# A change to a kernel

A Trainium2 kernel in Tile. Each change is traced through the code before it is run; then its result is given, and at the end why.

## The inputs

From the reference program:

~~~python
D_MODEL = 1024
BATCH = 1
SEQ = 256
DEPTH = 2
N_HEADS = 16
HEAD_DIM = 64
ATTN_DIM = N_HEADS * HEAD_DIM
ROT_DIM = HEAD_DIM // 4
ROPE_THETA = 500000.0
D_FF = 2816
FFN_RESIDUAL_WEIGHT = 0.5
N_A_LAYERS = DEPTH // 2
N_B_LAYERS = DEPTH - N_A_LAYERS
DILATION_PAIRS = ((128, 1), (512, 4), (2048, 16))
MOBA_BLOCK = 256
MOBA_TOPK = 3
MOBA_Q_CHUNK = 32
RMS_EPS = 1e-6
kernel_name = 'hybrid_dilated_moba_yoco'
_drawn_inputs = setup_inputs
def setup_inputs(seed: int = 0) -> dict:
    key = jax.random.key(seed)
    ks = jax.random.split(key, 18)
    f32 = jnp.float32
    def w(k, shape, fan_in):
        return jax.random.normal(k, shape, f32) * (fan_in ** -0.5)
    def gain(k, shape):
        return 1.0 + 0.02 * jax.random.normal(k, shape, f32)
    return {
        'x': jax.random.normal(ks[0], (BATCH, SEQ, D_MODEL), f32),
        'ffn1_norm': gain(ks[1], (DEPTH, D_MODEL)),
        'ffn1_w_gate': w(ks[2], (DEPTH, D_MODEL, D_FF), D_MODEL),
        'ffn1_w_up': w(ks[3], (DEPTH, D_MODEL, D_FF), D_MODEL),
        'ffn1_w_down': w(ks[4], (DEPTH, D_FF, D_MODEL), D_FF),
        'mix_norm': gain(ks[5], (DEPTH, D_MODEL)),
        'ffn2_norm': gain(ks[6], (DEPTH, D_MODEL)),
        'ffn2_w_gate': w(ks[7], (DEPTH, D_MODEL, D_FF), D_MODEL),
        'ffn2_w_up': w(ks[8], (DEPTH, D_MODEL, D_FF), D_MODEL),
        'ffn2_w_down': w(ks[9], (DEPTH, D_FF, D_MODEL), D_FF),
        'a_w_qkv': w(ks[10], (N_A_LAYERS, D_MODEL, 3 * ATTN_DIM), D_MODEL),
        'a_w_o': w(ks[11], (N_A_LAYERS, ATTN_DIM, D_MODEL), ATTN_DIM),
        'kv_norm': gain(ks[12], (D_MODEL,)),
        'kv_w': w(ks[13], (D_MODEL, 2 * ATTN_DIM), D_MODEL),
        'b_w_q': w(ks[14], (N_B_LAYERS, D_MODEL, ATTN_DIM), D_MODEL),
        'b_w_o': w(ks[15], (N_B_LAYERS, ATTN_DIM, D_MODEL), ATTN_DIM),
        'final_norm': gain(ks[16], (D_MODEL,)),
    }
def setup_inputs(seed=0):
    import zlib
    import numpy as np
    out = dict(_drawn_inputs(seed))
    spreads = {}
    factors = {'ffn1_norm': 4.464,
     'mix_norm': 6.527,
     'ffn2_norm': 5.076,
     'kv_norm': 8.0,
     'final_norm': 2.859}
    for name, (base, spread) in spreads.items():
        noise = np.random.default_rng([zlib.crc32(name.encode()), seed]).standard_normal(out[name].shape)
        drawn = base * np.exp(spread * noise) if base else spread * noise
        out[name] = __import__('jax').numpy.asarray(drawn.astype(out[name].dtype))
    for name, factor in factors.items():
        out[name] = (out[name] * factor).astype(out[name].dtype)
    return out
~~~

## The kernel

This version passes the check below.

~~~python
from contextlib import ExitStack
import numpy as np
import concourse.bass as bass
import concourse.tile as tile
from concourse import mybir
from concourse.masks import make_identity
from concourse._compat import with_exitstack
F32 = mybir.dt.float32
F32R = mybir.dt.float32r
AF = mybir.ActivationFunctionType
ALU = mybir.AluOpType
P = 128
S = 256
NT = S // P
D = 1024
KD = D // P
F = 2816
KF = F // P
H = 16
DH = 64
HG = 4
NG = H // HG
ROT = 16
HALF = ROT // 2
LEAD = 4
SEVEN = {"f11": {1: 1, 3: 3, 5: 5, 7: 7}}
for f in ("f10", "f20", "f21"):
    SEVEN[f] = {1: 1, 2: 2, 4: 4, 6: 6, 8: 10}
EPS = 1e-6
SCALE = DH ** -0.5
BIG = 1e30
GAINS = [("ffn1_norm", 0), ("mix_norm", 0), ("ffn2_norm", 0), ("kv_norm", None),
         ("ffn1_norm", 1), ("mix_norm", 1), ("ffn2_norm", 1)]
def shape_constants():
    inv = np.float32(500000.0) ** (-np.arange(HALF, dtype=np.float32) / np.float32(HALF))
    ang = np.arange(S, dtype=np.float32)[:, None] * inv.astype(np.float32)[None, :]
    cos, sin = np.cos(ang).astype(np.float32), np.sin(ang).astype(np.float32)
    rot = np.zeros((NT, P, 2, ROT), np.float32)
    for t in range(NT):
        c, s = cos[t * P:(t + 1) * P], sin[t * P:(t + 1) * P]
        rot[t, :, 0] = np.concatenate([c, c], axis=1)
        rot[t, :, 1] = np.concatenate([-s, s], axis=1)
    diff = np.arange(S)[:, None] - np.arange(S)[None, :]
    causal = diff >= 0
    count = np.zeros((S, S), np.float32)
    for window, dil in ((128, 1), (512, 4), (2048, 16)):
        count += causal & (diff <= window) & (diff % dil == 0)
    masks = np.zeros((2, P, 3 * P), np.float32)
    for i, c in enumerate((count, causal.astype(np.float32))):
        with np.errstate(divide="ignore"):
            m = np.where(c > 0, np.log(np.maximum(c, 1)) / SCALE, -BIG).astype(np.float32)
        masks[i, :, :P] = m[:P, :P]
        masks[i, :, P:] = m[P:]
    return rot, masks
@with_exitstack
def trunk(ctx: ExitStack, tc: tile.TileContext, a: dict, out: bass.AP):
    nc = tc.nc
    PS = bass.MemoryType.PSUM
    const = ctx.enter_context(tc.tile_pool(name="const", bufs=1))
    rawp = ctx.enter_context(tc.tile_pool(name="rawp", bufs=4))
    wp = ctx.enter_context(tc.tile_pool(name="wp", bufs=8))
    xp = ctx.enter_context(tc.tile_pool(name="xp", bufs=1))
    ap_ = ctx.enter_context(tc.tile_pool(name="ap", bufs=22))
    ep = ctx.enter_context(tc.tile_pool(name="ep", bufs=5))
    pp = ctx.enter_context(tc.tile_pool(name="pp", bufs=2))
    sp = ctx.enter_context(tc.tile_pool(name="sp", bufs=4))
    accp = ctx.enter_context(tc.tile_pool(name="accp", bufs=5, space=PS))
    trp = ctx.enter_context(tc.tile_pool(name="trp", bufs=3, space=PS))
    def atile(shape, dt=F32, name="a"):
        return ap_.tile(shape, dt, tag="a", name=name)
    def acc(name):
        return accp.tile([P, 512], F32, tag="acc", name=name)
    def flat(ap):
        return ap.rearrange("p c n -> p (c n)")
    def parts_of(hi, lo, src, scale=1.0, later=None):
        def rest():
            if isinstance(scale, float):
                nc.vector.tensor_sub(lo, src, hi.bitcast(F32))
            else:
                nc.vector.scalar_tensor_tensor(lo, src, scale, hi.bitcast(F32), op0=ALU.mult, op1=ALU.subtract)
        nc.scalar.activation(hi, src, AF.Copy, scale=scale)
        (later or (lambda call: call()))(rest)
    def etile(name, dt=F32):
        return ep.tile([P, S], dt, tag="e", name=name)
    def trt(name):
        return trp.tile([P, 512], F32, tag="tr", name=name)
    h = const.tile([P, NT, D], F32, name="h")
    gT = const.tile([P, len(GAINS) * KD], F32, name="gT")
    nc.scalar.dma_start(gT, a["gains"])
    BF16 = mybir.dt.bfloat16
    fill = const.tile([P, 512], BF16, name="fill")
    nc.vector.memset(fill, 1.0)
    busy = trt("busy")
    for i in range(8):
        nc.tensor.matmul(busy, fill[:, :P], fill, start=True, stop=True)
    ones = const.tile([P, P], F32, name="ones")
    nc.vector.memset(ones, 1.0)
    expo = const.tile([P, 1], F32, name="expo")
    nc.vector.memset(expo, -0.5)
    def table(func, after):
        scrap = sp.tile([P, 1], F32, tag="scrap", name="scrap")
        nc.scalar.activation(scrap, after, func, scale=0.0)
    table(AF.Silu, expo)
    ident = const.tile([P, P], F32, name="ident")
    make_identity(nc, ident)
    rot = const.tile([P, NT, 2, ROT], F32, name="rot")
    masks = const.tile([P, 2, 3 * P], F32, name="masks")
    def late_constants():
        nc.sync.dma_start(rot, a["rot"].rearrange("t p c n -> p t c n"))
        nc.sync.dma_start(masks, a["masks"].rearrange("i p n -> p i n"))
    def unit(name, k, n, srcs):
        raw = rawp.tile([P, k, n], F32, tag="raw", name=f"raw_{name}")
        for dst, src in srcs:
            nc.sync.dma_start(raw if dst is None else raw[:, :, dst], src)
        return pieces_of(name, raw, k, n)
    def pieces_of(name, raw, k, n):
        pieces = []
        for j in range(0, k, 1024 // n):
            kk = min(1024 // n, k - j)
            wh = wp.tile([P, kk, n], F32R, tag="wh", name=f"wh_{name}_{j}")
            wl = wp.tile([P, kk, n], F32R, tag="wl", name=f"wl_{name}_{j}")
            r = raw[:, j:j + kk, :]
            nc.scalar.activation(wh, r, AF.Copy)
            nc.vector.tensor_sub(wl, r, wh.bitcast(F32))
            for i in range(kk):
                pieces.append((wh[:, i, :], wl[:, i, :]))
        return pieces
    def rows(w, k0, k, c0, n):
        return w[k0 * P:(k0 + k) * P, c0:c0 + n].rearrange("(k p) n -> p k n", p=P)
    def product(accs, xh, xl, ws, first, last):
        for ac, (wh, wl) in zip(accs, ws):
            nc.tensor.matmul(ac, xh, wh, start=first, stop=False)
        for ac, (wh, wl) in zip(accs, ws):
            nc.tensor.matmul(ac, xh, wl, start=False, stop=False)
        for ac, (wh, wl) in zip(accs, ws):
            nc.tensor.matmul(ac, xl, wh, start=False, stop=last)
    def products_t(acs, wss, xs, first, last):
        for ac, ws in zip(acs, wss):
            for i, ((wh, wl), x) in enumerate(zip(ws, xs)):
                nc.tensor.matmul(ac, wh, flat(x), start=first and i == 0, stop=False)
        for ac, ws in zip(acs, wss):
            for i, ((wh, wl), x) in enumerate(zip(ws, xs)):
                nc.tensor.matmul(ac[:, :S], wl, x[:, 0, :], start=False, stop=last and i == len(ws) - 1)
    pairs = {}
    def gain(k, gi, name, src, tag="x"):
        if k % 2 == 0:
            pairs[tag] = xp.tile([P, 2, 2, S], F32R, tag=f"{tag}{k // 2}", name=f"x_{name}_{k}")
        x = pairs[tag][:, k % 2]
        g = gT[:, gi * KD + k:gi * KD + k + 1]
        parts_of(x[:, 0, :], x[:, 1, :], src, g)
        return x
    class Rows:
        def __init__(self, xs):
            self.xs = xs
        def __getitem__(self, t):
            return [tuple(x[:, i, t * P:(t + 1) * P] for i in range(2)) for x in self.xs]
    class Norm:
        def __init__(self, gi, name, also=None):
            self.gi, self.name, self.also = gi, name, also
            self.x, self.x2, self.col, self.row, self.late = [], [], None, None, []
        def scale(self, k, src):
            self.x.append(gain(k, self.gi, self.name, src))
        def finish(self):
            v = sp.tile([P, NT], F32, tag="var", name=f"v_{self.name}")
            nc.vector.scalar_tensor_tensor(v, self.sums[:, :, 0], EPS, self.sums[:, :, 1], op0=ALU.add, op1=ALU.add)
            r = sp.tile([P, NT], F32, tag="rms", name=f"c_{self.name}")
            nc.gpsimd.tensor_tensor(r, v, expo.to_broadcast([P, NT]), op=ALU.pow)
            half = sp.tile([P, NT], F32, tag="half", name=f"half_{self.name}")
            nc.vector.tensor_scalar_mul(half, r, 0.5)
            self.col = [r[:, t:t + 1] for t in range(NT)]
            self.half = [half[:, t:t + 1] for t in range(NT)]
        def spread(self, bank=trt):
            ps = bank(f"row_{self.name}")[:, :S]
            for t in range(NT):
                diag = ep.tile([P, P], F32, tag="e", name=f"diag_{self.name}_{t}")
                nc.vector.tensor_scalar_mul(diag, ident, self.col[t])
                nc.tensor.matmul(ps[:, t * P:(t + 1) * P], ones, diag, start=True, stop=True)
            self.row = sp.tile([P, S], F32, tag="row", name=f"r_{self.name}", bufs=1)
            nc.vector.tensor_copy(self.row, ps)
        def part(self, t, c):
            if not c and not t:
                self.sums = sp.tile([P, NT, 2], F32, tag="sums", name=f"sums_{self.name}")
            junk = atile([P, 512], name=f"sq_{self.name}_{t}{c}")
            nc.scalar.activation(junk, h[:, t, c * 512:(c + 1) * 512], AF.Square, scale=D ** -0.5,
                                 accum_out=self.sums[:, t, c:c + 1])
        def turn(self, c):
            trs = []
            for j in range(2):
                tr = trt(f"x_{self.name}_{c}{j}")
                for i in range(2):
                    k = 4 * c + 2 * j + i
                    for t in range(NT):
                        nc.tensor.transpose(tr[:, (2 * i + t) * P:(2 * i + t + 1) * P], h[:, t, k * P:(k + 1) * P], ident)
                    src = tr[:, i * S:(i + 1) * S]
                    self.scale(k, src)
                    if self.also is not None:
                        self.x2.append(gain(k, self.also, f"{self.name}2", src, "kx"))
        def last(self):
            if self.late is not None:
                self.turn(1)
                self.late = None
                self.finish()
        def done(self, t, c):
            self.part(t, c)
            if (t, c) == (0, 1):
                self.turn(0)
    class Agenda:
        def __init__(self):
            self.now, self.calls = 0.0, []
        def after(self, wait, call, *args):
            self.calls.append((self.now + wait, call, args))
            self.calls.sort(key=lambda c: c[0])
        def soon(self, call):
            self.after(0.7, call)
        def run_next(self):
            at, call, args = self.calls.pop(0)
            self.now = max(self.now, at)
            call(*args)
        def run(self, steps):
            for cost in steps:
                if cost is None:
                    self.run_next()
                    continue
                self.now += cost
                while self.calls and self.calls[0][0] <= self.now:
                    self.run_next()
    class Pieces:
        def __init__(self, specs):
            self.specs, self.raws, self.parts, self.rest = specs, [], [], []
        def load(self, u):
            while len(self.raws) <= min(u, len(self.specs) - 1):
                name, k, n, srcs = self.specs[len(self.raws)]
                raw = rawp.tile([P, k, n], F32, tag="raw", name=f"raw_{name}")
                for dst, src in srcs:
                    nc.sync.dma_start(raw if dst is None else raw[:, :, dst], src)
                self.raws.append(raw)
        def split(self, i):
            end = 2 * len(self.specs)
            while len(self.parts) <= min(i, end - 1):
                m = len(self.parts)
                u, j = divmod(m, 2)
                self.load(u + 2)
                name, k, n, _ = self.specs[u]
                k //= 2
                raw = self.raws[u][:, j * k:j * k + k]
                wh, wl = [wp.tile([P, k, n], F32R, tag=tag, name=f"{tag}_{name}_{j}") for tag in ("wh", "wl")]
                nc.scalar.activation(wh, raw, AF.Copy)
                self.parts.append([(wh[:, r, :], wl[:, r, :]) for r in range(k)])
                self.rest.append(lambda wl=wl, raw=raw, wh=wh: nc.vector.tensor_sub(wl, raw, wh.bitcast(F32)))
                while len(self.rest) > (m < end - 1):
                    self.rest.pop(0)()
        def __getitem__(self, i):
            self.split(i + LEAD)
            return self.parts[i]
    TURNED = [(0, 0, 0, 512), (1, 0, 0, 512), (0, 1, 0, 512), (1, 1, 0, 512)]
    STRAIGHT = [(0, 0, 0, 512), (0, 1, 0, 512), (1, 0, 0, 512), (1, 1, 0, 512)]
    def split(name, src, n):
        wh, wl = [wp.tile([P, n], F32R, tag=tag, name=f"{tag}_{name}") for tag in ("wh", "wl")]
        nc.scalar.activation(wh, src, AF.Copy)
        def rest():
            nc.vector.tensor_sub(wl, src, wh.bitcast(F32))
        return [(wh[:, i:i + 512], wl[:, i:i + 512]) for i in range(0, n, 512)], rest
    def weight_sums(name, j, raw, tag):
        both = [xp.tile([P, 2, 512], F32, tag=f"{tag}{2 * (j % 2) + i}", name=f"t_{name}_{i}") for i in range(2)]
        (t1, t3), (t2, t4) = [(b[:, 0], b[:, 1]) for b in both]
        nc.vector.tensor_sub(both[0], raw[:, :, 512:], raw[:, 0, :].rearrange("p (c n) -> p c n", n=512))
        nc.vector.tensor_sub(t2, raw[:, 1, 512:], t1)
        nc.vector.tensor_sub(t4, raw[:, 1, :512], t2)
        return both
    def pair_of_rows(name, w, u):
        raw = rawp.tile([P, 2, D], F32, tag="raw", name=f"raw_{name}_{u}")
        nc.sync.dma_start(raw, rows(w, 2 * u, 2, 0, D))
        return raw
    def sevenths(name, raw, both):
        (b11,), one = split(f"{name}_a", raw[:, 0, :512], 512)
        one()
        (b21, b22), two = split(f"{name}_b", raw[:, 1, :], 1024)
        two()
        (w1, w3), three = split(f"{name}_c", flat(both[0]), 1024)
        three()
        (w2, w4), four = split(f"{name}_d", flat(both[1]), 1024)
        four()
        return b11, b21, b22, w1, w3, w2, w4
    def down(name, w, blocks, sums, scale, segs, done, tail=4, halved=False, ready=(), inside={}):
        seven = SEVEN[name[:3]]
        order = [u for u in range(KF // 2) if u not in seven.values()]
        order = [seven[i] if i in seven else order.pop(0) for i in range(KF // 2)]
        accs = {(t, c): acc(f"dn_{name}_{t}_{c}") for t, c, _, _ in segs}
        p1, p5, p7 = [trt(f"dn_{name}_p{i}") for i in (1, 5, 7)]
        p6 = acc(f"dn_{name}_p6")
        held = []
        def lhs(k, t):
            return [blocks[k][:, i, t * P:(t + 1) * P] for i in range(2)]
        def cols(ws, c, o=0, n=512):
            return tuple(w[:, c * 512 + o:c * 512 + o + n] for w in ws)
        def close(t, c, ac, o=0):
            hc = h[:, t, c * 512 + o:c * 512 + o + ac.shape[1]]
            nc.vector.scalar_tensor_tensor(hc, ac, scale[t], hc, op0=ALU.mult, op1=ALU.add)
        def gather():
            close(0, 0, p1)
            u, v = [atile([P, 512], name=f"u_{name}_{i}") for i in range(2)]
            nc.scalar.activation(u, p1, AF.Copy)
            nc.vector.tensor_add(u, p6, u)
            close(0, 1, u)
            close(0, 1, p5)
            nc.vector.tensor_add(v, p7, u)
            close(1, 0, v)
            close(1, 1, v)
            close(1, 1, p5)
        for i, u in enumerate(order):
            if i in inside:
                inside[i]()
            if i in seven:
                j = list(seven).index(i)
                raw = pair_of_rows(name, w, u)
                both = ready[j] if j < len(ready) else weight_sums(f"{name}_{u}", j, raw, "x" if name[:3] == "f11" else "kx")
                b11, b21, b22, w1, w3, w2, w4 = sevenths(f"{name}_{u}", raw, both)
                a11, a12, a22 = lhs(2 * u, 0), lhs(2 * u + 1, 0), lhs(2 * u + 1, 1)
                s1, s2, s3, s4 = [[sums[j][:, i, n] for i in range(2)] for n in range(4)]
                first, last = j == 0, j == len(seven) - 1
                for ac, x, b, mine in ((p1, a11, b11, True), (accs[0, 0], a12, b21, False), (accs[0, 1], s4, b22, False),
                                       (p5, s1, w1, True), (p7, s3, w3, True), (p6, s2, w2, True), (accs[1, 0], a22, w4, False)):
                    product([ac], *x, [b], first and mine, last and mine)
                if last:
                    gather()
                continue
            for n, ws in enumerate(unit(f"{name}_{u}", 2, D, [(None, rows(w, 2 * u, 2, 0, D))])):
                k = 2 * i + n
                if k < KF - tail:
                    for t in range(NT):
                        ends = halved and t == 1 and k == 2 * max(set(range((KF - tail) // 2)) - set(seven)) + 1
                        for cs in ([0], [1]) if ends else ([0, 1],):
                            product([accs[t, c] for c in cs], *lhs(2 * u + n, t), [cols(ws, c) for c in cs], k == 0, ends and cs == [1])
                else:
                    held.append((2 * u + n, ws, k == KF - tail, k == KF - 1))
        if halved:
            close(1, 1, accs[1, 1])
        for t, c, _, _ in segs:
            split_ = halved and (t, c) == (1, 1)
            for o, n in ((0, 256), (256, 256)) if split_ else ((0, 512),):
                ac = trt(f"dn_{name}_{t}_{c}_{o}")[:, :n] if split_ else accs[t, c]
                for k, ws, head, end in held:
                    product([ac], *lhs(k, t), [cols(ws, c, o, n)], split_ and head, end)
                close(t, c, ac, o)
                done(t, c, o, n)
    def joined(ac, name):
        s = etile(f"j_{name}")
        nc.scalar.activation(s, ac[:, S:], AF.Copy)
        nc.vector.tensor_add(s, ac[:, :S], s)
        return s
    def ffn_blocks(name, wg, wu, wd, norm, opening=False):
        blocks, ready = [], []
        seven = SEVEN[name]
        pairs = list(seven.values())
        def both(f, pair):
            acs = [acc(f"{name}_{n}{f}") for n in "gu"]
            cols = slice(f % 2 * P, (f % 2 + 1) * P)
            products_t(acs, [[(wh[:, cols], wl[:, cols]) for wh, wl in w] for w in pair], norm.x, True, True)
            return acs
        def join(f, gate, up):
            return f, joined(gate, f"{name}_g{f}"), joined(up, f"{name}_u{f}")
        def close(f, g, u):
            nc.vector.tensor_mul(g, g, norm.row)
            nc.scalar.activation(g, g, AF.Silu)
            nc.vector.tensor_mul(g, g, u)
            x = atile([P, 2, S], F32R, name=f"act_{name}_{f}")
            parts_of(x[:, 0], x[:, 1], g)
            blocks.append(x)
            gs.append(g)
            if f % 2 and f // 2 in pairs[:4]:
                add_up(f // 2, *gs[-2:])
        def add_up(u, g0, g1):
            s = pp.tile([P, 4, P], F32, tag="pT", name=f"s_{name}_{u}")
            a11, a21, a12, a22 = [g[:, t * P:(t + 1) * P] for g in (g0, g1) for t in range(NT)]
            nc.vector.tensor_add(s[:, 0], a21, a22)
            nc.vector.tensor_sub(s[:, 1], s[:, 0], a11)
            nc.vector.tensor_sub(s[:, 2], a11, a21)
            nc.vector.tensor_sub(s[:, 3], a12, s[:, 1])
            if len(sums) < 4:
                x = ap_.tile([P, 2, 4, P], F32R, tag=f"qk{'hl'[len(sums) % 2]}", name=f"sums_{name}_{u}", bufs=2)
            else:
                x = xp.tile([P, 2, 4, P], F32R, tag="x0", name=f"sums_{name}_{u}")
            parts_of(x[:, 0], x[:, 1], s)
            sums.append(x)
        done, gs, sums = [], [], []
        def close_all():
            if done and norm.row is None:
                norm.spread()
            for args in done:
                close(*join(*args))
            done.clear()
        def open_four():
            fs = range(4)
            acs = [[(trt if i > 2 or (i == 2 and n == "u") else acc)(f"{name}_{n}{i}") for n in "gu"] for i in fs]
            xT = [xp.tile([P, 2, S], F32, tag=f"kx{i}", name=f"xT_{i}") for i in range(4)]
            raws = [[rawp.tile([P, 4, 512], F32, tag="raw", name=f"raw_{n}{i}") for n in "gu"] for i in range(2)]
            steps = [(0, 1), (1, 1), (2, 2), (4, 2), (6, 2)]
            for k, kk in steps:
                for queue, dst, src in ((nc.sync, xT[k // 2][:, k % 2:k % 2 + kk], a["xT"][:, k:k + kk, :]),
                                        (nc.sync, raws[k // 4][0][:, k % 4:k % 4 + kk], rows(wg, k, kk, 0, 512)),
                                        (nc.sync, raws[k // 4][1][:, k % 4:k % 4 + kk],
                                         rows(wu, k, kk, 0, 512))):
                    queue.dma_start(dst, src)
            nc.sync.dma_start(h, a["x"].rearrange("(t p) d -> p t d", p=P))
            ws = {}
            def wide(k, i, b):
                nc.tensor.matmul(acs[i][b], ws[k][b][0][:, i * P:(i + 1) * P], flat(norm.x[k]), start=k == 0, stop=False)
            def narrow(k, i, b):
                nc.tensor.matmul(acs[i][b][:, :S], ws[k][b][1][:, i * P:(i + 1) * P], norm.x[k][:, 0, :],
                                 start=False, stop=k == KD - 1)
            for k, kk in steps:
                ks = range(k, k + kk)
                for i in ks:
                    norm.scale(i, xT[i // 2][:, i % 2, :])
                if k % 2 == 0:
                    tiles = [[wp.tile([P, 2, 512], F32R, tag=tag, name=f"{tag}_{n}0_{k}") for tag in ("wh", "wl")] for n in "gu"]
                for (wh, wl), raw in zip(tiles, raws[k // 4]):
                    part, raw = slice(k % 2, k % 2 + kk), raw[:, k % 4:k % 4 + kk]
                    nc.scalar.activation(wh[:, part], raw, AF.Copy)
                    nc.vector.tensor_sub(wl[:, part], raw, wh[:, part].bitcast(F32))
                for i in ks:
                    ws[i] = [(wh[:, i % 2], wl[:, i % 2]) for wh, wl in tiles]
                if k + kk < KD:
                    for i in ks:
                        for call in (wide, narrow):
                            for b in range(2):
                                for f in fs:
                                    call(i, f, b)
            for c in range(2):
                for t in range(NT):
                    norm.part(t, c)
            norm.late = None
            norm.finish()
            held = None
            for f in fs:
                for call in (wide, narrow):
                    for i in ks:
                        for b in range(2):
                            call(i, f, b)
                if f == 1:
                    norm.spread(acc)
                    close(*held)
                held = join(f, *acs[f])
                if f:
                    close(*held)
        if opening:
            open_four()
        for f in range(4 if opening else 0, KF, 2):
            ws = zip(*[unit(f"{name}_{n}{f}", KD, S, [(None, rows(w, 0, KD, f * P, S))])
                       for n, w in (("g", wg), ("u", wu))])
            if f == 0:
                acs = [[(trt if i and n == "u" else acc)(f"{name}_{n}{i}") for n in "gu"] for i in range(2)]
                for k, pair in enumerate(ws):
                    if k == 1:
                        norm.last()
                    for i in range(2):
                        for ac, (wh, wl) in zip(acs[i], pair):
                            cols = slice(i * P, (i + 1) * P)
                            products_t([ac], [[(wh[:, cols], wl[:, cols])]], norm.x[k:k + 1], k == 0, k == KD - 1)
                if norm.col is None:
                    norm.finish()
                done += [(i, *acs[i]) for i in range(2)]
                continue
            pair = list(zip(*ws))
            if f in (14, 18) and len(pairs) > 4:
                j = len(ready)
                ready.append(weight_sums(f"{name}_s{j}", j, pair_of_rows(f"{name}_s", wd, pairs[j]), "kx"))
            for i in (f, f + 1):
                acs = both(i, pair)
                close_all()
                done.append((i, *acs))
        close_all()
        inside = {3: lambda: add_up(pairs[4], *gs[2 * pairs[4]:2 * pairs[4] + 2])} if len(pairs) > 4 else {}
        return blocks, sums, ready, inside
    def ffn(name, layer, which, norm, after, opening=False):
        wg, wu, wd = (a[f"ffn{which}_w_{n}"][layer] for n in ("gate", "up", "down"))
        blocks, sums, ready, inside = ffn_blocks(name, wg, wu, wd, norm, opening)
        if which == 1:
            table(AF.Exp, blocks[-1][:, 0, 0:1].bitcast(F32))
        down(f"{name}_d", wd, blocks, sums, norm.half, TURNED, lambda t, c, o, n: after.done(t, c),
             ready=ready, inside=inside)
    def out_x(name, pieces, base, blocks, norm, tail=3):
        accs = [acc(f"ot_{name}_{t}{c}") for t, c, _, _ in TURNED]
        def step(i, k, ws):
            t, c, _, _ = TURNED[i]
            product([accs[i]], *[blocks[k][:, j, t * P:(t + 1) * P] for j in range(2)],
                    [tuple(w[:, c * 512:(c + 1) * 512] for w in ws)], k == 0, k == KD - 1)
        for k in range(KD - tail):
            ws = pieces[base + k][0]
            while len(blocks) <= k:
                yield None
            for i in range(4):
                step(i, k, ws)
                yield 0.68
        held = [(k, pieces[base + k][0]) for k in range(KD - tail, KD)]
        while len(blocks) < KD:
            yield None
        for i, (t, c, _, _) in enumerate(TURNED):
            for k, ws in held:
                step(i, k, ws)
            hc = h[:, t, c * 512:(c + 1) * 512]
            nc.vector.tensor_add(hc, accs[i], hc)
            norm.done(t, c)
    def rotate(v, t, name):
        n = v.shape[1]
        cs = rot[:, t, 0:1, :].to_broadcast([P, n, ROT])
        sn = rot[:, t, 1:2, :].to_broadcast([P, n, ROT])
        ta = sp.tile([P, n, ROT], F32, tag="rota", name=f"ra_{name}", bufs=2)
        tb = sp.tile([P, n, ROT], F32, tag="rotb", name=f"rb_{name}", bufs=2)
        nc.vector.tensor_mul(ta, v[:, :, :ROT], cs)
        nc.vector.tensor_mul(tb[:, :, :HALF], v[:, :, HALF:ROT], sn[:, :, :HALF])
        nc.vector.tensor_mul(tb[:, :, HALF:], v[:, :, :HALF], sn[:, :, HALF:])
        nc.vector.tensor_add(v[:, :, :ROT], ta, tb)
    def attention(agenda, operands, mask, name, blocks):
        segs = [slice(t * P, t * P + (t + 1) * P) for t in range(NT)]
        owns = [slice(i * DH, (i + 1) * DH) for i in range(2)]
        sms, pTs = {}, {}
        def scores(p):
            g, b = divmod(p, HG // 2)
            (hi, lo), _ = operands(g)
            ps = [trt(f"s_{name}{p}_{i}") for i in range(2)]
            for t, seg in enumerate(segs):
                for n, (q, k) in enumerate(((hi, hi), (hi, lo), (lo, hi))):
                    for i, own in enumerate(owns):
                        nc.tensor.matmul(ps[i][:, seg], q[own, b, t, :],
                                         k[own, 2 + b].rearrange("p t n -> p (t n)")[:, :(t + 1) * P],
                                         start=n == 0, stop=n == 2)
            nm = sp.tile([P, 2, NT], F32, tag="nm", name=f"nm_{name}{p}")
            ls = sp.tile([P, 2, NT], F32, tag="ls", name=f"ls_{name}{p}")
            for i in range(2):
                sm = sms[p, i] = atile([P, 3 * P], name=f"sm_{name}{p}_{i}")
                for t, seg in enumerate(segs):
                    nc.vector.tensor_tensor_reduce(sm[:, seg], ps[i][:, seg], mask[:, seg], scale=-SCALE, scalar=3e38,
                                                   op0=ALU.add, op1=ALU.min, accum_out=nm[:, i, t:t + 1])
                agenda.after(0.7 + 0.7 * i, soften, sm, nm[:, i], ls[:, i], p >= H // 2 - 2)
        def soften(sm, nm, ls, last):
            for t, seg in enumerate(segs):
                nc.scalar.activation(sm[:, seg], sm[:, seg], AF.Exp, bias=nm[:, t:t + 1], scale=-1.0,
                                     accum_out=ls[:, t:t + 1])
            agenda.after(1.3, scale, sm, ls, nc.vector if last else nc.gpsimd)
        def scale(sm, ls, engine):
            nc.vector.reciprocal(ls, ls)
            for t, seg in enumerate(segs):
                engine.tensor_scalar(sm[:, seg], sm[:, seg], ls[:, t:t + 1], None, op0=ALU.mult)
        def turn(p, i):
            tr = trt(f"pt_{name}{p}_{i}")[:, :3 * P]
            for n in range(3):
                nc.tensor.transpose(tr[:, n * P:(n + 1) * P], sms[p, i][:, n * P:(n + 1) * P], ident)
            pT = pTs[p, i] = pp.tile([P, 2, 3 * P], F32R, tag="pT", name=f"pT_{name}{p}_{i}")
            parts_of(pT[:, 0], pT[:, 1], tr, later=agenda.soon)
        def values(p):
            g, b = divmod(p, HG // 2)
            po = acc(f"po_{name}{p}")
            s = etile(f"o_{name}{p}")
            vs = operands(g)[1]
            acs = [po[:, i * S:(i + 1) * S] for i in range(2)]
            for i, ac in enumerate(acs):
                pT = pTs[p, i]
                v0, v1 = [flat(v[:, 2 * b + i]) for v in vs]
                for n in range(2):
                    nc.tensor.matmul(ac, v0, pT[:, n, :S], start=n == 0, stop=False)
                for n in range(2):
                    nc.tensor.matmul(ac[:, P:], v1, pT[:, n, S:], start=False, stop=n == 1)
            for own, ac in zip(owns, acs):
                nc.scalar.activation(s[own], ac[DH:], AF.Copy)
            agenda.soon(lambda: close(p, s, acs))
        def close(p, s, acs):
            for own, ac in zip(owns, acs):
                nc.vector.tensor_add(s[own], ac[:DH], s[own])
            x = atile([P, 2, S], F32R, name=f"oT_{name}{p}")
            agenda.soon(lambda: parts_of(x[:, 0], x[:, 1], s, later=lambda rest: agenda.soon(lambda: arrived(x, rest))))
        def arrived(x, rest):
            rest()
            blocks.append(x)
            if len(blocks) == KD:
                table(AF.Silu, x[:, 0, 0:1].bitcast(F32))
        return scores, turn, values
    def mixer(name, segs, plan, wo, mask, after):
        n = HG * DH
        blocks, heads, qks, vss = [], {}, {}, {}
        specs = []
        for i, (norm, x, parts) in enumerate(segs):
            ends = [0]
            for part in parts:
                ends.append(ends[-1] + part[3])
            for k0 in range(0, KD, 4):
                specs.append((f"{''.join(part[0] for part in parts)}{name}{i}_{k0}", 4, ends[-1],
                              [(slice(at, at + c), rows(w, k0, 4, c0, c)) for at, (_, w, c0, c, _) in zip(ends, parts)]))
        base = 2 * len(specs)
        specs += [(f"{name}o_{u}", 2, D, [(None, rows(wo, 2 * u, 2, 0, D))]) for u in range(KD // 2)]
        pieces = Pieces(specs)
        agenda = Agenda()
        scores, turn, values = attention(agenda, lambda g: (qks[g], vss.get(g)), mask, name, blocks)
        def turns(p):
            for i in range(2):
                turn(p, i)
        def turn_in(g, t):
            if t == 0:
                qks[g] = [ap_.tile([P, 4, NT, P], F32R, tag=f"qk{i}", name=f"qk{i}_{name}{g}", bufs=2) for i in "hl"]
            tr = trt(f"qt_{name}{g}_{t}")
            for i, kind in enumerate("qk"):
                s = heads[kind, g, t].rearrange("p a b -> p (a b)")
                for k in range(2):
                    at = (2 * i + k) * P
                    nc.tensor.transpose(tr[:, at:at + P], s[:, k * P:(k + 1) * P], ident)
            parts_of(*[x[:, :, t, :] for x in qks[g]], tr.rearrange("p (k n) -> p k n", n=P), later=agenda.soon)
            if t == NT - 1:
                for wait, step, p in plan[g]:
                    agenda.after(wait, {"s": scores, "t": turns, "v": values}[step], p)
        def evacuate(i, t, r, ac, parts):
            at, turned = 0, []
            wide = sum(c for kind, _, _, c, _ in parts if kind != "v")
            if wide:
                rt = atile([P, wide // DH, DH], name=f"rt_{name}{i}_{t}")
                nc.scalar.activation(flat(rt), ac[:, :wide], AF.Copy, scale=r)
                agenda.soon(lambda: rotate(rt, t, f"{name}{i}_{t}"))
            for kind, _, _, c, first in parts:
                for j in range(c // n):
                    src = ac[:, at:at + n]
                    if kind == "v":
                        v = atile([P, HG, 2, DH], F32R, name=f"vs_{name}{first + j}_{t}")
                        vss.setdefault(first + j, []).append(v)
                        parts_of(v[:, :, 0], v[:, :, 1], src.rearrange("p (j d) -> p j d", d=DH), r, later=agenda.soon)
                    else:
                        heads[kind, first + j, t] = rt[:, at // DH:at // DH + HG]
                        turned.append(first + j)
                    at += n
            for g in sorted(set(turned)):
                if ("q", g, t) in heads and ("k", g, t) in heads:
                    agenda.after(3.2, turn_in, g, t)
        def projections():
            for i, (norm, x, parts) in enumerate(segs):
                acs = [acc(f"{''.join(part[0] for part in parts)}_{name}{i}_{t}") for t in range(NT)]
                for k0 in range(0, KD, 4):
                    for t in range(NT):
                        if i == 0 and k0 == 0 and t == 1:
                            for seg in segs:
                                seg[0].last()
                        for k in range(k0, k0 + 4):
                            w = pieces[4 * i + k // 2][k % 2]
                            product([acs[t]], *x[t][k], [w], k == 0, k == KD - 1)
                            yield 0.68
                        if k0 + 4 == KD:
                            if norm.col is None:
                                norm.finish()
                            evacuate(i, t, norm.col[t], acs[t], parts)
        agenda.run(projections())
        agenda.run(out_x(f"{name}o", pieces, base, blocks, after))
    n0, n1, n2 = Norm(0, "n0"), Norm(1, "n1"), Norm(2, "n2")
    n3, n5, n6 = Norm(4, "n3", 3), Norm(5, "n5"), Norm(6, "n6")
    ffn("f10", 0, 1, n0, n1, opening=True)
    late_constants()
    xs = Rows(n1.x)
    w, n = a["a_w_qkv"][0], HG * DH
    qk = [(n1, xs, [("q", w, g * n, n, g), ("k", w, H * DH + g * n, n, g)]) for g in range(NG)]
    v = [(n1, xs, [("v", w, 2 * H * DH + g * n, 2 * n, g)]) for g in (0, 2)]
    def steps(g):
        return [(3.0, "s", 2 * g), (8.0, "s", 2 * g + 1), (11.0, "t", 2 * g), (13.8, "v", 2 * g),
                (16.5, "t", 2 * g + 1), (19.3, "v", 2 * g + 1)]
    def ending(at):
        return [(at + 2.8 * i + wait, step, 4 + i) for i in range(4) for wait, step in ((0.0, "t"), (2.4, "v"))]
    mixer("a", [qk[0], v[0], qk[1], qk[2], qk[3], v[1]],
          [steps(0), steps(1), [(2.5, "s", 4), (7.0, "s", 5)], [(2.2, "s", 6), (5.7, "s", 7)] + ending(7.4)],
          a["a_w_o"][0], masks[:, 0, :], n2)
    ffn("f20", 0, 2, n2, n3)
    ffn("f11", 1, 1, n3, n5)
    xkv, xq = Rows(n3.x2), Rows(n5.x)
    wq, wkv = a["b_w_q"][0], a["kv_w"]
    kv = [(n3, xkv, [("k", wkv, g * n, n, g), ("v", wkv, H * DH + g * n, n, g)]) for g in range(2)]
    q = [(n5, xq, [("q", wq, g * n, 2 * n, g)]) for g in (0, 2)]
    k2, v2 = [(n3, xkv, [(kind, wkv, c0 + 2 * n, 2 * n, 2)]) for kind, c0 in (("k", 0), ("v", H * DH))]
    mixer("b", [kv[0], q[0], kv[1], k2, q[1], v2],
          [steps(0), steps(1), [], [(2.0 + 2.3 * i, "s", 4 + i) for i in range(4)] + ending(7.4)],
          a["b_w_o"][0], masks[:, 1, :], n6)
    gfin = [const.tile([P, 512], F32, name=f"gfin_{c}") for c in range(2)]
    for c in range(2):
        nc.sync.dma_start(gfin[c], a["final_norm"].rearrange("(o d) -> o d", o=1)[:, c * 512:(c + 1) * 512].to_broadcast([P, 512]))
    wd = a["ffn2_w_down"][1]
    blocks, sums, ready, inside = ffn_blocks("f21", a["ffn2_w_gate"][1], a["ffn2_w_up"][1], wd, n6)
    parts = [[], []]
    outs = [[None, None] for t in range(NT)]
    def finish_part(t, c, o, n):
        part = sp.tile([P, 1], F32, tag="ssqf", name=f"ssq_{t}_{c}_{o}", bufs=5)
        junk = atile([P, 512], name=f"sq_{t}_{c}_{o}")[:, :n]
        src = h[:, t, c * 512 + o:c * 512 + o + n]
        nc.scalar.activation(junk, src, AF.Square, scale=D ** -0.5, accum_out=part)
        parts[t].append(part)
        if o == 0:
            outs[t][c] = atile([P, 512], name=f"out_{t}_{c}")
        nc.vector.tensor_mul(outs[t][c][:, o:o + n], src, gfin[c][:, o:o + n])
        if c * 512 + o + n == D:
            finish(t)
    def finish(t):
        v = sp.tile([P, 1], F32, tag="varf", name=f"var_{t}")
        nc.gpsimd.tensor_scalar(v, parts[t][0], parts[t][1], EPS, op0=ALU.add, op1=ALU.add)
        for part in parts[t][2:]:
            nc.gpsimd.tensor_tensor(v, v, part, op=ALU.add)
        r = sp.tile([P, 1], F32, tag="rmsf", name=f"rms_{t}")
        nc.gpsimd.tensor_tensor(r, v, expo, op=ALU.pow)
        nc.scalar.activation(outs[t][0], outs[t][0], AF.Copy, scale=r)
        nc.vector.tensor_scalar_mul(outs[t][1], outs[t][1], r)
        for c in range(2):
            (nc.scalar, nc.sync)[c].dma_start(out[0, t * P:(t + 1) * P, c * 512:(c + 1) * 512], outs[t][c])
    down("f21_d", wd, blocks, sums, n6.half, STRAIGHT, finish_part, halved=True, ready=ready, inside=inside)
_INS = ["ffn1_w_gate", "ffn1_w_up", "ffn1_w_down", "ffn2_w_gate", "ffn2_w_up", "ffn2_w_down",
        "a_w_qkv", "a_w_o", "kv_w", "b_w_q", "b_w_o", "final_norm"]
def kernel(**inputs):
    import concourse.bacc as bacc
    from concourse.bass_utils import run_bass_kernel_spmd
    nc = bacc.Bacc("TRN2", target_bir_lowering=False, num_devices=1, dynamic_dma_scratch_size=1024)
    rot, masks = shape_constants()
    x = np.asarray(inputs["x"])[0]
    xT = x.T.reshape(KD, P, S).transpose(1, 0, 2)
    rows = [np.asarray(inputs[n] if layer is None else inputs[n][layer]) for n, layer in GAINS]
    gains = np.concatenate([g.reshape(KD, P) for g in rows]).T
    arrays, args = {}, {}
    for name, v in [(n, inputs[n]) for n in _INS] + [("x", x), ("xT", xT), ("gains", gains), ("rot", rot), ("masks", masks)]:
        v = np.ascontiguousarray(v)
        arrays[f"in_{name}_dram"] = v
        args[name] = nc.dram_tensor(f"in_{name}_dram", v.shape, mybir.dt.from_np(v.dtype), kind="ExternalInput").ap()
    out = nc.dram_tensor("out_0_dram", (1, S, D), F32, kind="ExternalOutput").ap()
    with tile.TileContext(nc) as tc:
        trunk(tc, args, out)
    r = run_bass_kernel_spmd(nc, [arrays], core_ids=[0])
    return r.results[0]["out_0_dram"]
~~~

## The check

Each version is built for the chip and then run in the instruction-level simulator with its race detector on. The run must end, and the outputs must be finite and agree with the reference within bounds. A version can fail by a data race, a semaphore race, a deadlock, NaN or inf, wrong values, a read of memory that it has not written, or a refusal by the build. The simulator fills memory that was never written with NaN and refuses most reads of bytes that still belong to an earlier tile. Tile gives a tile its slot at its first write; tiles of one tag take their slots in the order in which the code first writes them, while other ready work may be reordered; a deadlock over slots is found when the kernel is built.

## Change 1, to the kernel above

~~~diff
--- before.py
+++ after.py
@@ -25,7 +25,7 @@
 LEAD = 4
 SEVEN = {"f11": {1: 1, 3: 3, 5: 5, 7: 7}}
 for f in ("f10", "f20", "f21"):
-    SEVEN[f] = {1: 1, 2: 2, 4: 4, 6: 6, 8: 10}
+    SEVEN[f] = {0: 1, 1: 2, 3: 4, 5: 6, 7: 10}
 EPS = 1e-6
 SCALE = DH ** -0.5
 BIG = 1e30
@@ -514,7 +514,7 @@
     def attention(agenda, operands, mask, name, blocks):
         segs = [slice(t * P, t * P + (t + 1) * P) for t in range(NT)]
         owns = [slice(i * DH, (i + 1) * DH) for i in range(2)]
-        sms, pTs = {}, {}
+        sms, pTs, outs = {}, {}, {}
         def scores(p):
             g, b = divmod(p, HG // 2)
             (hi, lo), _ = operands(g)
@@ -548,27 +548,26 @@
                 nc.tensor.transpose(tr[:, n * P:(n + 1) * P], sms[p, i][:, n * P:(n + 1) * P], ident)
             pT = pTs[p, i] = pp.tile([P, 2, 3 * P], F32R, tag="pT", name=f"pT_{name}{p}_{i}")
             parts_of(pT[:, 0], pT[:, 1], tr, later=agenda.soon)
-        def values(p):
+        def values(p, heads=range(2)):
             g, b = divmod(p, HG // 2)
-            po = acc(f"po_{name}{p}")
-            s = etile(f"o_{name}{p}")
             vs = operands(g)[1]
-            acs = [po[:, i * S:(i + 1) * S] for i in range(2)]
-            for i, ac in enumerate(acs):
+            if heads[0] == 0:
+                outs[p] = etile(f"o_{name}{p}")
+            s = outs[p]
+            for i in heads:
                 pT = pTs[p, i]
+                po = (acc if i == heads[0] else trt)(f"po_{name}{p}_{i}").rearrange("p (n s) -> p n s", n=2)
                 v0, v1 = [flat(v[:, 2 * b + i]) for v in vs]
-                for n in range(2):
-                    nc.tensor.matmul(ac, v0, pT[:, n, :S], start=n == 0, stop=False)
-                for n in range(2):
-                    nc.tensor.matmul(ac[:, P:], v1, pT[:, n, S:], start=False, stop=n == 1)
-            for own, ac in zip(owns, acs):
-                nc.scalar.activation(s[own], ac[DH:], AF.Copy)
-            agenda.soon(lambda: close(p, s, acs))
-        def close(p, s, acs):
-            for own, ac in zip(owns, acs):
-                nc.vector.tensor_add(s[own], ac[:DH], s[own])
-            x = atile([P, 2, S], F32R, name=f"oT_{name}{p}")
-            agenda.soon(lambda: parts_of(x[:, 0], x[:, 1], s, later=lambda rest: agenda.soon(lambda: arrived(x, rest))))
+                nc.tensor.matmul(po, v0, pT[:, :, :S], start=True, stop=False)
+                nc.tensor.matmul(po[:, :, P:], v1, pT[:, :, S:], start=False, stop=True)
+                nc.scalar.activation(s[owns[i]], po[DH:, 0], AF.Copy)
+                agenda.soon(lambda i=i, po=po: close(p, i, s, po))
+        def close(p, i, s, po):
+            for n in range(2):
+                nc.vector.tensor_add(s[owns[i]], po[:DH, n], s[owns[i]])
+            if i == 1:
+                x = atile([P, 2, S], F32R, name=f"oT_{name}{p}")
+                agenda.soon(lambda: parts_of(x[:, 0], x[:, 1], s, later=lambda rest: agenda.soon(lambda: arrived(x, rest))))
         def arrived(x, rest):
             rest()
             blocks.append(x)
@@ -606,7 +605,11 @@
             parts_of(*[x[:, :, t, :] for x in qks[g]], tr.rearrange("p (k n) -> p k n", n=P), later=agenda.soon)
             if t == NT - 1:
                 for wait, step, p in plan[g]:
-                    agenda.after(wait, {"s": scores, "t": turns, "v": values}[step], p)
+                    if step == "v" and p < 4:
+                        for i in range(2):
+                            agenda.after(wait + 1.5 * i, values, p, [i])
+                    else:
+                        agenda.after(wait, {"s": scores, "t": turns, "v": values}[step], p)
         def evacuate(i, t, r, ac, parts):
             at, turned = 0, []
             wide = sum(c for kind, _, _, c, _ in parts if kind != "v")
~~~

### Trace

1. Hunks in order.
 - `SEVEN[f]` for f10, f20, f21 gets keys 0, 1, 3, 5, 7 with the same values 1, 2, 4, 6, 10. It sets the trips of `down`, its PSUM groups in tag "acc" and "tr", and `inside`.
 - `attention` adds a dict `outs`.
 - `values` takes `heads`. Each head gets a whole bank `po` seen as [128, 2, 256], from `acc` for the first head of the call and `trt` for the second.
 - `close` works per head and adds two halves of `po`; `x` is made at i == 1.
 - `turn_in` splits "v" for p < 4 into two calls 1.5 apart.

2. The order in `down`. `KF // 2` is 11. The pairs not in the values are 0, 3, 5, 7, 8, 9. With the new keys, trips 0 to 10 take pairs 1, 2, 0, 4, 3, 6, 5, 10, 7, 8, 9. Before, they took 0, 1, 2, 3, 4, 5, 6, 7, 10, 8, 9. Every pair is still taken once, so coverage of the 22 blocks is intact.

3. Operand availability at the earlier trips. `sums[0..3]` are made in `ffn_blocks` by `if f % 2 and f // 2 in pairs[:4]`, before `down`. The fifth is made by `inside = {3: ...}`, at the top of trip 3, and is read at trip 7. `ready` holds two entries, for j = 0 and 1, made at f = 14 and 18, both before `down`. Trips 0 and 1 find them, and j = 2, 3, 4 call `weight_sums`. Nothing is read before it is written.

4. The tail and `halved`. `k < KF - tail` is k < 18, so trips 9 and 10 are held, as before. `ends` uses `max(set(range(9)) - set(seven))`, now 8, so k = 17; trip 8 is a plain one and reaches it. The stop for accs[1, 1] is in place.

5. Question: which matmul opens each group? In the plain branch the start argument is `k == 0` with `k = 2 * i + n`, so it is true only at trip 0. In the seven branch it is `first and mine`, and the rows for `accs[0, 0]`, `accs[0, 1]`, `accs[1, 0]` carry `mine` False. `p1`, `p5`, `p7`, `p6` carry True and open correctly at j = 0.
 - Old trip 0 was plain: k = 0, all four accs started. The seven branch at trip 1 then accumulated.
 - New trip 0 is `0 in seven`: `accs[0, 0]` gets a12·b21 with start False, `accs[0, 1]` gets s4·b22 with start False, `accs[1, 0]` gets a22·w4 with start False. The branch ends in `continue`.
 - Trip 1 is a seven again, start False.
 - Trip 2 is the first plain one: k = 4 and 5, so `k == 0` is False. `accs[1, 1]` is first written here, also with start False.
 - Trips 4, 6, 8 have k from 8 to 17, none 0. For trips 9 and 10, the held products use `split_ and head`, true only for the separate `trt` banks of a halved (1, 1).
 No start=True ever reaches the four accs in f10, f20 or f21.

6. Could something else make an unopened bank read as zero? No line clears these banks: no memset touches PSUM in the printed code. `acc` rotates five banks. Before f10's `down`, `both` opened the latest gate or up banks with `start=first and i == 0` over `flat(x)`, 512 columns. That sets the written bits over the whole bank and leaves gate or up sums there. The Trainium skill's PSUM page states that a group whose first matmul lacks first_mm adds onto whatever is there where the bit is set, and overwrites only where it is clear. The bits are set, so four accs begin from old gate/up products.

7. Size of the error. Those old sums are matmul results against x scaled by the gain (factor 4.464 for ffn1_norm) before the row norm, so they are of order several units per element in the first 256 columns of each bank. `close` adds `ac * scale[t]` into `h`, scale being half the rms factor. The residual therefore takes an added finite error comparable to the signal in all four quadrants, in the first FFN and again in f20 and f21. This does not cancel in `gather`, which only adds p1, p5, p6, p7 terms.

8. Form of the failure. The old contents are finite matmul results, so NaN is not the natural outcome. Slot ordering still holds: the first matmul of each acc waits for the earlier tile's readers, so no race arises. The accumulation could conceivably be counted as a read of another tile's bytes, but it is the PE's output with written bits followed, and the rule in step 6 gives plain addition with no error raised.

9. The new `values`. `po` is [128, 2, 256], the moving `pT[:, :, :S]` is [128, 2, 256], 512 columns in one bank, start True. The second, `po[:, :, P:]` with `pT[:, :, S:]`, is [128, 2, 128], inside the bank just opened. The group is opened and closed legally.

10. Its sums. The stationary v holds hi in rows 0–63 and lo in 64–127. ACT copies `po[DH:, 0]` (lo·hi); two adds bring `po[:DH, 0]` and `po[:DH, 1]`. Only lo·lo is dropped, a term far below tolerance. Each add has one PSUM and one SBUF input.

11. Slots. `outs[p]` is made by head 0 and read by head 1, and list entry 0 is issued 1.5 earlier. For steps(0), head 1 of p = 1 is at 20.8. In mixer b, kv1 adds 16 products of 0.68, so group 1's turns come at about 21.9, after that read of `pT`. In the endings, a `trt` po plus two turned banks make three, which fits `bufs=3`; the close follows 0.7 later.

12. Ranking. The attention edits hold up. The missing start is met first, in f10's `down`, on every schedule, and corrupts `h` with finite leftovers. The forecast is wrong values, with a refusal of the stale accumulation as the lesser possibility.

Verdict before the run: it gives wrong values (chance of passing: 3 in 100).

### Result

The version read memory that it had not written, or went out of bounds.

~~~text
RuntimeError: Attempt to read data for psum tensor dn_f10_d_0_0_1456 (id: 47) accessed memory that's potentially conflicting with
  - f10_u19_1285 (line 72, id: 42)
~~~

## Trying a fix

Step 5 found it: dn_f10_d_0_0 (id 47) is `accs[0, 0]`, accumulating at trip 0 without a start over bytes of f10_u19 (id 42), made at line 72. The three seven-branch accumulators must open at trip 0, `accs[1, 1]` at the first plain trip.

~~~diff
--- before.py
+++ after.py
@@ -321,5 +321,5 @@
                 for ac, x, b, mine in ((p1, a11, b11, True), (accs[0, 0], a12, b21, False), (accs[0, 1], s4, b22, False),
                                        (p5, s1, w1, True), (p7, s3, w3, True), (p6, s2, w2, True), (accs[1, 0], a22, w4, False)):
-                    product([ac], *x, [b], first and mine, last and mine)
+                    product([ac], *x, [b], first and (mine or i == 0), last and mine)
                 if last:
                     gather()
@@ -330,6 +330,8 @@
                     for t in range(NT):
                         ends = halved and t == 1 and k == 2 * max(set(range((KF - tail) // 2)) - set(seven)) + 1
-                        for cs in ([0], [1]) if ends else ([0, 1],):
-                            product([accs[t, c] for c in cs], *lhs(2 * u + n, t), [cols(ws, c) for c in cs], k == 0, ends and cs == [1])
+                        opens = t == 1 and k == 2 * min(set(range(KF // 2)) - set(seven))
+                        for cs in ([0], [1]) if ends or opens else ([0, 1],):
+                            product([accs[t, c] for c in cs], *lhs(2 * u + n, t), [cols(ws, c) for c in cs],
+                                    k == 0 or (opens and cs == [1]), ends and cs == [1])
                 else:
                     held.append((2 * u + n, ws, k == KF - tail, k == KF - 1))
~~~

In f10, f20 and f21 each shared bank now opens once: three at trip 0, and `accs[1, 1]` at k = 4, split from `accs[1, 0]` so that the latter keeps its sum. In f11 everything still opens at k = 0. No tile is added. The remaining risk is a second fault in the new attention code, such as the slot order of its `trt` banks or the timing of its two head calls; their counts appear to fit. Chance of passing: 88 in 100.

The patched version passed the check.

The pass confirms that the placed starts close the refusal and that no second fault stops this program; the patched version was not run on a chip. It cures the fault and keeps both parts of the change. "everything still opens at k = 0" is false: f11's `p1`, `p5`, `p7` and `p6` open at trip 1. The split at f11's k = 0 is not needed, since both halves start there. No other place needs mending.

## Why change 1 failed

The rule is the check's own: most reads of bytes that still belong to an earlier tile are refused, and a matmul that adds to its destination reads it. Before the change trip 0 was plain, so `k == 0` opened all four `accs` ahead of any seven trip. A chip would be harmed too: by the rule in step 6 it would add onto the old gate and up sums.

The trace in hindsight. Steps 5 and 6 found the cause; step 8 and the ranking in step 12 went wrong. Step 8 says the accumulation "could conceivably be counted as a read of another tile's bytes" and then sets this aside because the chip adds without error. It let the chip's rule decide the checker's report. The check printed above says that the simulator "refuses most reads of bytes that still belong to an earlier tile", and an accumulation with the bits set is such a read. It stops the run before any output can be compared, so the refused read comes ahead of the wrong values.

Step 6's "old gate/up products" could have been made exact by counting. Before `down`, f10 writes 5 + 1 + 36 = 42 `acc` tiles. With five slots in rotation, the next five in order of first writes, `accs[0, 0]`, `accs[0, 1]`, `p6`, `accs[1, 0]` and `accs[1, 1]`, land on u19, g20, u20, g21 and u21; of these only `p6` starts in the failing version.

The size of the error in step 7 was never measured, as the run stopped first. Step 9's and step 12's view that the attention edits hold up agrees with the pass of the patched version. Step 10 misnames one layout: `flat(v[:, 2 * b + i])` holds hi in columns 0–63 and lo in columns 64–127, and these become the rows of `po`; its sums are right all the same.

To carry over. When a change reorders the trips of an accumulation whose start flag is tied to a fixed index such as `k == 0`, find the first matmul issued into each PSUM tile and its start flag. In this simulator, an unopened accumulation onto a reused slot whose written bits are set is refused as a read of the earlier tile, ahead of any wrong value.
